# A change to a kernel

A Trainium2 kernel in raw Bass. Each change is traced through the code before it is run; then its result is given, and at the end why.

## The inputs

From the reference program:

~~~python
D_MODEL = 1024
BATCH = 1
SEQ = 512
DEPTH = 2
DEC_BATCH = 8
DEC_SEQ = 16
PAST_LEN = 256
CHUNK = 64
D_CONV = 512
N_CONV_HEADS = 8
CONV_WIDTH = 3
D_POOL = 512
POOL_WINDOWS = (2, 4, 8, 16)
N_POOL_GROUPS = len(POOL_WINDOWS)
POOL_GROUP = D_POOL // N_POOL_GROUPS
POOL_STATE = max(POOL_WINDOWS) - 1
D_MIX = D_CONV + D_POOL
D_IN = 3 * D_CONV + D_POOL
D_FF = 2816
N_MEM = 256
N_XHEADS = 4
XHEAD_DIM = D_MODEL // N_XHEADS
EPS = 1e-6
kernel_name = "hybrid_conv_pool_streaming_encoder_step"
_drawn_inputs = setup_inputs
def setup_inputs(seed: int = 0) -> dict:
    key = jax.random.key(seed)
    ks = jax.random.split(key, 24)
    nrm = lambda k, shape, s: jax.random.normal(k, shape, jnp.float32) * s
    return {
        "x_prompt": nrm(ks[0], (BATCH, SEQ, D_MODEL), 1.0),
        "x_sample": nrm(ks[1], (DEC_BATCH, DEC_SEQ, D_MODEL), 1.0),
        "mem_prompt": nrm(ks[2], (BATCH, N_MEM, D_MODEL), 1.0),
        "cache_mem_k": nrm(ks[3], (DEPTH, DEC_BATCH, N_MEM, N_XHEADS, XHEAD_DIM), 1.0),
        "cache_mem_v": nrm(ks[4], (DEPTH, DEC_BATCH, N_MEM, N_XHEADS, XHEAD_DIM), 1.0),
        "state_conv": nrm(ks[5], (DEPTH, DEC_BATCH, CONV_WIDTH - 1, D_CONV), 1.0),
        "state_pool": nrm(ks[6], (DEPTH, DEC_BATCH, POOL_STATE, D_POOL), 1.0),
        "ffn_norm": 1.0 + nrm(ks[7], (DEPTH, 2, D_MODEL), 0.05),
        "ffn_w_in": nrm(ks[8], (DEPTH, 2, D_MODEL, 2 * D_FF), D_MODEL ** -0.5),
        "ffn_w_out": nrm(ks[9], (DEPTH, 2, D_FF, D_MODEL), D_FF ** -0.5),
        "mix_norm": 1.0 + nrm(ks[10], (DEPTH, D_MODEL), 0.05),
        "mix_w_in": nrm(ks[11], (DEPTH, D_MODEL, D_IN), D_MODEL ** -0.5),
        "conv_w": nrm(ks[12], (DEPTH, CONV_WIDTH, D_CONV), CONV_WIDTH ** -0.5),
        "pool_w": nrm(ks[13], (DEPTH, N_POOL_GROUPS, POOL_GROUP, POOL_GROUP), POOL_GROUP ** -0.5),
        "pool_scale": 1.0 + nrm(ks[14], (DEPTH, D_POOL), 0.05),
        "mix_w_out": nrm(ks[15], (DEPTH, D_MIX, D_MODEL), D_MIX ** -0.5),
        "xattn_norm": 1.0 + nrm(ks[16], (DEPTH, D_MODEL), 0.05),
        "mem_norm": 1.0 + nrm(ks[17], (DEPTH, D_MODEL), 0.05),
        "xattn_wq": nrm(ks[18], (DEPTH, D_MODEL, D_MODEL), D_MODEL ** -0.5),
        "xattn_wkv": nrm(ks[19], (DEPTH, D_MODEL, 2 * D_MODEL), D_MODEL ** -0.5),
        "xattn_wo": nrm(ks[20], (DEPTH, D_MODEL, D_MODEL), D_MODEL ** -0.5),
        "final_norm": 1.0 + nrm(ks[21], (D_MODEL,), 0.05),
    }
def setup_inputs(seed=0):
    import zlib
    import numpy as np
    out = dict(_drawn_inputs(seed))
    spreads = {}
    factors = {'xattn_norm': 8.0}
    for name, (base, spread) in spreads.items():
        noise = np.random.default_rng([zlib.crc32(name.encode()), seed]).standard_normal(out[name].shape)
        drawn = base * np.exp(spread * noise) if base else spread * noise
        out[name] = __import__('jax').numpy.asarray(drawn.astype(out[name].dtype))
    for name, factor in factors.items():
        out[name] = (out[name] * factor).astype(out[name].dtype)
    return out
~~~

## The kernel

This version passes the check below. Parts that the changes do not touch are left out, as marked.

~~~python
import concourse.bass as bass
from concourse import mybir
from contextlib import ExitStack
D = 1024
P = 128
DEPTH = 2
TP, NB, TD = 512, 8, 16
T = TP + NB * TD
HT = T // 2
DC = 512
DFF = 2816
NMEM = 256
NH = 4
CW = 3
PS = 15
EPS = 1e-6
KC = D // P
GROUPS = (8, 8, 6)
GSTART = (0, 8, 16)
R_FFN, R_FINAL, R_GAINS, R_PSCALE, R_CONV = 0, 32, 40, 88, 96
N_PAR = 120
G_FFN, G_NEXT, G_MIX, G_ATT, G_MEM, G_PSCALE, G_CONV = (0, 8), 16, 24, 32, 40, 48, 52
N_FFN = 69
FFN_IN = (1, 25, 49)
FFN_OUT = (17, 41, 61)
M_P, M_SP = (2, 3, 6, 8), (7, 10)
M_C, M_V, M_B = (4, 5, 19, 20), (9, 11, 21, 22), (14, 16, 23, 25)
M_PW, M_SC = (12, 13, 17, 18), (15, 24)
M_OUT = 26
N_MIX = 34
A_Q = 1
A_KB, A_TK = (9, 10, 12, 14), (11, 13, 15, 17)
A_VB, A_S, A_TP, A_PV = (16, 19, 21, 22), (18, 20, 25, 26), (23, 24, 29, 30), (27, 28, 31, 32)
A_WO = 33
N_ATT = 41
I_FFN = (0, N_FFN + N_MIX + N_ATT)
I_MIX, I_ATT = N_FFN, N_FFN + N_MIX
N_LAYER = 2 * N_FFN + N_MIX + N_ATT
SHIFT = -N_LAYER % 4
N_PRO = 8
MIX_STEPS = [("P", 0), ("P", 1), ("C", 0), ("C", 1), ("P", 2), ("p", 0), ("P", 3), ("V", 0), ("p", 1), ("V", 1),
             ("W", 0), ("W", 1), ("B", 0), ("c", 0), ("B", 1), ("W", 2), ("W", 3), ("C", 2), ("C", 3), ("V", 2),
             ("V", 3), ("B", 2), ("c", 1), ("B", 3)]
ATT_STEPS = [("K", 0), ("K", 1), ("k", 0), ("K", 2), ("k", 1), ("K", 3), ("k", 2), ("V", 0), ("k", 3), ("S", 0),
             ("V", 1), ("S", 1), ("V", 2), ("V", 3), ("T", 0), ("T", 1), ("S", 2),
             ("S", 3), ("O", 0), ("O", 1), ("T", 2), ("T", 3), ("O", 2), ("O", 3)]
LATE = {("T", 2): ("V", 2), ("T", 3): ("V", 3)}
HID_Q = 38
HID_LAYER = 60
KEY_SLOTS, SCORE_SLOT, OUT_SLOT = (1, 0), 3, 2
H_FFN0, H_MIX, H_Q, H_KV, H_WO, H_FFN1 = 0, 68, 92, 100, 116, 124
PARAM_LOADS = 7
class Counts:
    def __init__(self, eng, sems, settled, settles=False):
        self.settled = settled
        self.eng, self.sems, self.n, self.last, self.settles = eng, sems, {}, None, settles
    def value(self, name, more=0):
        return self.n.get(name, 0) + more
    def take(self, name, n=1):
        self.n[name] = self.n.get(name, 0) + n
        self.eng.wait_ge(self.sems[name], self.value(name))
        if self.settles:
            self.settle()
    def settle(self):
        self.eng.sem_inc(self.settled, 1)
    def note(self, name, n=1):
        self.n[name] = self.n.get(name, 0) + n
    def did(self, name):
        self.note(name)
        self.last = name
    def own(self):
        if self.last:
            self.eng.wait_ge(self.sems[self.last], self.value(self.last))
def program(nc, x_prompt, x_sample, mem_prompt, cache_k, cache_v, state_conv, state_pool, ffn_norm,
# ... lines 75 to 78 left out
    ALU, ACT, AX = mybir.AluOpType, mybir.ActivationFunctionType, mybir.AxisListType
    ds = bass.ds
    ctx = ExitStack()
    with ctx:
        def sb(name, shape, dt=f32):
            return ctx.enter_context(nc.sbuf_tensor(name, shape, dt))
        xT = sb("xT", [P, KC, T])
        X = sb("X", [P, 2, KC, T], f32r)
        Xflat = X[:, :, :, :].rearrange("p a k t -> p (a k t)")
        H = sb("H", [P, 2, KC, T], f32r)
        Hf = H[:, :, :, :].bitcast(f32)
        raw = sb("raw", [P, 2, 2048])
        W = sb("W", [P, 2, 4, 1024], f32r)
        Mr = sb("Mr", [P, 2048], f32r)
        Mf = sb("Mf", [P, 7040])
# ... lines 94 to 103 left out
        small = sb("small", [P, 48])
        mem_rows = memT[:, :, :].rearrange("p k m -> p (k m)").rearrange("p (c d) -> p c d", c=2)
        gain_row = Mf[:, 5 * D:6 * D]
        psum = ctx.enter_context(nc.psum_tensor("psum", [P, 4096], f32))
        tmp = [Mf[:, i * T:(i + 1) * T] for i in range(4)]
        gate, val, sq = tmp[0:2], tmp[2:4], tmp[0:2]
        PX = PS + TP + NB * (PS + 16)
        UX = 2 + TP + NB * 18
# ... lines 112 to 116 left out
        pfx_conv = Mf[:, 5928:5992].rearrange("p (g b t) -> p g b t", g=4, t=2)
        kv_st = [Mf[:, 2560 + i * 512:2560 + (i + 1) * 512].rearrange("p (c f) -> p c f", c=2) for i in range(4)]
        prob = [Mf[:, 4608 + i * 1024:4608 + (i + 1) * 1024].rearrange("p (t m) -> p t m", t=4) for i in range(2)]
        qblk, pblk = Mf[:, 0:2176], Mf[:, 2176:4352]
        k_dec = [Mf[:, 4352 + i * 1024:4352 + (i + 1) * 1024] for i in range(2)]
        p_dec, o_dec = Mf[:, 6400:6656], Mf[:, 6656:6912]
        KTp = Xflat[:, 0:4096].rearrange("p (a k m) -> p a k m", a=2, k=KC)
        memx = Xflat[:, 4096:8192].rearrange("p (a k m) -> p a k m", a=2, k=KC)
        PT = [Xflat[:, 4096 + i * 2048:6144 + i * 2048].rearrange("p (a c t) -> p a c t", a=2, c=2) for i in range(2)]
        Vp = [Xflat[:, 8192:10240].rearrange("p (c f) -> p c f", c=2), Mr[:, :].rearrange("p (c f) -> p c f", c=2)]
        pw = Mr[:, 0:1024].rearrange("p (a g f) -> p a g f", a=2, g=4)
        names = """x_loaded0 x_loaded1 x_loaded2 x_loaded3 x_loaded4 x_copied counts_made mem_loaded rows_loaded misc_loaded consts raw_full0 raw_full1 w_hi w_ready item_ready
            item_done mem_sq mem_ms mem_rstd xn_hi x_sq xn_ready sq_added recip_done rstd_ready gate_silu hid_f32
            hid_hi hid_ready par_ready pw_hi pw_ready part_hi memx_ready exp_done prob_ready nmax_ready nmax_dec mem_scaled settled_sp settled_pool settled_act settled_dve settled_pe stage_free stage_sent
            kv_sent k_sent dec_zeroed k_turned k_copied scores_done q_placed dec_exp p_scaled p_turned p_placed
            raw_used o_copied o_turned o_hi o_placed a_step v_step gain_loaded ms_made ms_read y_turned y_made y_sent""".split()
        S = {n: ctx.enter_context(nc.semaphore(n)) for n in names}
        def slot_of(n):
            return (n + N_PRO + (SHIFT if n >= I_ATT + A_WO else 0)) % 4
        def bank(s, b, lo=0, hi=512):
            return psum[:, (2 * s + b) * 512 + lo:(2 * s + b) * 512 + hi]
        def slot(s):
            return psum[:, s * 1024:(s + 1) * 1024]
        def tok(s):
            return slot(s).rearrange("p (b t) -> p b t", b=2)[:, :, 0:HT]
        def two(ap):
            return ap.rearrange("p (b t) -> p b t", b=2)
        def samples(ap, off, n):
            return ap[:, off:off + NB * n].rearrange("p (b t) -> p b t", b=NB)
        def diag(blk, c):
            return blk[:, c * 1024:c * 1024 + 1152].rearrange("p (e s) -> p e s", s=144)[:, :, 0:16]
        def raw_half(h):
            return raw[:, (h // 2) % 2, :].rearrange("p (k n) -> p k n", n=256)[:, :, (h % 2) * P:(h % 2 + 1) * P]
        def w_half(a, h):
            return W[:, a, h % 4, :].rearrange("p (k n) -> p k n", n=P)
        def done_value(l, n):
            return l * N_LAYER + (N_PRO + n + 1)
        def hidden(a, q):
            return H[:, a, q, :] if isinstance(q, int) else H[:, a, ds(q, 1), :].rearrange("p a t -> p (a t)")
        def dec_cols(a, c, n):
            return (a[:, :, TP + n * 32:TP + (n + 1) * 32] if isinstance(n, int) else a[:, :, ds(n * 32 + TP, 32)])\
                .rearrange("p (h c) (b t) -> p c b h t", c=2, b=2)[:, c]
        block = ctx.enter_context(nc.Block())
        @block.sync
        def _(sp):
            c = Counts(sp, S, S["settled_sp"], True)
            sp.dma_start(mem_rows, mem_prompt[0].rearrange("(c p) d -> p c d", p=P)).then_inc(S["mem_loaded"], 16)
            for t in range(5):
                src = x_prompt[0, t * P:(t + 1) * P, :] if t < 4 else x_sample.rearrange("b t d -> (b t) d")
                sp.dma_start(Mf[:, t * D:(t + 1) * D], src).then_inc(S[f"x_loaded{t}"], 16)
            sp.wait_ge(S["x_loaded2"], 16)
            def load(u, ap, k=KC):
                sp.dma_start(raw[:, u, 0:k * 256].rearrange("p (k n) -> p k n", n=256),
                             ap.rearrange("a (k p) n -> p (a k) n", p=P)).then_inc(S[f"raw_full{u}"], 16)
                c.note(f"raw_full{u}", 16)
            def freed():
                c.take("w_ready", 2)
            def w_in(l, w, col):
                return ffn_w_in[ds(l, 1), w, :, ds(col, 256)]
            load(0, w_in(0, 0, 0))
            load(1, w_in(0, 0, DFF))
            def ffn_loads(l, w):
                for g, (k, g0) in enumerate(zip(GROUPS, GSTART)):
                    for i in range(1 if w == 0 and g == 0 else 0, k // 2):
                        for u in range(2):
                            freed()
                            load(u, w_in(l, w, i * 256 + (g0 * P + u * DFF)))
                    for i in range(0, 2):
                        for u in range(2):
                            freed()
                            load(u, ffn_w_out[ds(l, 1), w, g0 * P:(g0 + k) * P, ds(i * 512 + u * 256, 256)], k)
            def matrix_loads(l, m, pairs):
                for i in range(0, pairs):
                    for u in range(2):
                        freed()
                        load(u, m[ds(l, 1), :, ds(i * 512 + u * 256, 256)])
            def cached(cache, l, b, u):
                sp.dma_start(raw[:, u, :].rearrange("p (c d) -> p c d", c=2),
                             cache[ds(l, 1), ds(b, 1), :, :, :].rearrange("a b (c p) h d -> p (a b c) (h d)", p=P))\
                    .then_inc(S[f"raw_full{u}"], 16)
                c.note(f"raw_full{u}", 16)
# ... lines 198 to 235 left out
        def _(pool):
            c = Counts(pool, S, S["settled_pool"], True)
            nc.gpsimd.memset(ident[:, :], 0.0).then_inc(S["consts"], 1)
            pool.wait_ge(S["consts"], 1)
            nc.gpsimd.affine_select(out=ident[:, :], in_=ident[:, :], compare_op=ALU.not_equal, fill=1.0,
                                    base=0, pattern=[[-1, P]], channel_multiplier=1).then_inc(S["consts"], 1)
            nc.gpsimd.memset(onesd[:, :], 1.0 / D).then_inc(S["consts"], 1)
            for t in range(PS):
                nc.gpsimd.memset(invc[:, t:t + 1], 1.0 / (t + 1)).then_inc(S["counts_made"], 1)
            pool.wait_ge(S["mem_rstd"], 1)
            for i in range(2):
                nc.gpsimd.tensor_scalar(mem_rows[:, i, :], mem_rows[:, i, :], small[:, 2 + i:3 + i], None,
                                        ALU.mult).then_inc(S["mem_scaled"], 1)
            pool.sem_inc(S["stage_free"], 1)
            def sent(l, n, s_out, p_out, col, rows):
                def end(b):
                    return (b % 4 + 1) * (rows + 16)
                pool.wait_ge(S["item_done"], done_value(l, n))
                c.settle()
                for b in range(NB):
                    pool.dma_start(s_out[ds(l, 1), b, :, col:col + 256].rearrange("a t f -> (a t) f"),
                                   stage[end(b) - rows:end(b), b // 4, :]).then_inc(S["stage_sent"], 16)
                pool.dma_start(p_out[ds(l, 1), :, :, col:col + 256].rearrange("a b t f -> (a b t) f"),
                               stage[16 - rows:16, 2, :]).then_inc(S["stage_sent"], 16)
                c.take("stage_sent", 16 * (NB + 1))
                pool.sem_inc(S["stage_free"], 1)
            for l in range(0, DEPTH):
                for j in range(2):
                    sent(l, I_MIX + M_SP[j], pool_s_out, pool_p_out, j * 256, PS)
                for j in range(2):
                    sent(l, I_MIX + M_SC[j], conv_s_out, conv_p_out, j * 256, 2)
                pool.wait_ge(S["hid_ready"], l * HID_LAYER + HID_Q)
                c.settle()
                nc.gpsimd.memset(qblk, 0.0).then_inc(S["dec_zeroed"], 1)
                for items, out, i0 in ((A_KB, mem_k_out, 0), (A_VB, mem_v_out, 2)):
                    for h in range(NH):
                        pool.wait_ge(S["item_done"], done_value(l, I_ATT + items[h]))
                        c.settle()
                        pool.dma_start(out[ds(l, 1), 0, :, h, :].rearrange("a (c p) d -> p (a c) d", p=P),
                                       kv_st[i0 + h % 2]).then_inc(S["kv_sent"], 16)
                        c.take("kv_sent", 16)
                        pool.sem_inc(S["k_sent"], 1)
                nc.gpsimd.memset(pblk, 0.0).then_inc(S["dec_zeroed"], 1)
            pool.wait_ge(S["item_done"], done_value(DEPTH - 1, I_FFN[1]))
            pool.dma_start(gain_row, final_norm.partition_broadcast(P)).then_inc(S["gain_loaded"], 16)
        @block.scalar
        def _(act):
            c = Counts(act, S, S["settled_act"])
            def split(h):
                if h % 2 == 0:
                    c.take(f"raw_full{(h // 2) % 2}", 16)
                c.own()
                nc.scalar.activation(w_half(0, h), raw_half(h), ACT.Copy).then_inc(S["w_hi"], 1)
                c.did("w_hi")
            def hi_part(m, gcol):
                c.own()
                nc.scalar.activation(X[:, 0, m, :], xT[:, m, :], ACT.Copy, scale=parl[:, gcol + m:gcol + m + 1])\
                    .then_inc(S["xn_hi"], 1)
                c.did("xn_hi")
            def square(m):
                c.own()
                nc.scalar.activation(sqsum[:, :] if m == 0 else sq[m % 2], xT[:, m, :], ACT.Square)\
                    .then_inc(S["x_sq"], 1)
                c.did("x_sq")
            def norm_part(m, gcol):
                hi_part(m, gcol)
                square(m)
            def rms():
                c.take("item_ready")
                c.note("item_done")
                c.take("recip_done")
                c.own()
                nc.scalar.activation(rstd[:, :], sqsum[:, :], ACT.Sqrt).then_inc(S["rstd_ready"], 1)
                c.did("rstd_ready")
            def hidden_hi(out, v):
                c.take("hid_f32")
                c.own()
                nc.scalar.activation(out, v, ACT.Copy).then_inc(S["hid_hi"], 1)
                c.did("hid_hi")
# ... lines 315 to 317 left out
            for i in range(2):
                c.own()
                nc.scalar.activation(Mf[:, 5 * D:6 * D], mem_rows[:, i, :], ACT.Square,
                                     accum_out=small[:, i:i + 1]).then_inc(S["mem_sq"], 1)
                c.did("mem_sq")
            act.wait_ge(S["mem_ms"], 1)
            c.own()
            nc.scalar.activation(small[:, 2:4], small[:, 2:4], ACT.Sqrt).then_inc(S["mem_rstd"], 1)
            c.did("mem_rstd")
            for t in (1, 3):
# ... lines 328 to 361 left out
            def update(m, h, gcol=None, more=True):
                c.take("item_ready")
                c.take("item_done")
                if gcol is not None:
                    norm_part(m, gcol)
                if more:
                    split(h + 4)
# ... lines 369 to 386 left out
            for l in range(0, DEPTH):
# ... lines 388 to 424 left out
                def mem_hi():
                    for k in range(KC):
                        c.own()
                        nc.scalar.activation(memx[:, 0, k, :], memT[:, k, :], ACT.Copy,
                                             scale=parl[:, G_MEM + k:G_MEM + k + 1]).then_inc(S["part_hi"], 1)
                        c.did("part_hi")
# ... lines 431 to 441 left out
                def part_hi(out, in_):
                    c.own()
                    nc.scalar.activation(out, in_, ACT.Copy).then_inc(S["part_hi"], 1)
                    c.did("part_hi")
                h = H_KV
                for kind, e in ATT_STEPS:
# ... lines 448 to 452 left out
                    if kind == "V":
# ... lines 454 to 456 left out
                        nc.scalar.activation(kv_st[2 + e % 2], two(slot(s))[:, :, 0:256], ACT.Copy)\
                            .then_inc(S["a_step"], 1)
                        c.did("a_step")
                        part_hi(Vp[0][:, :, e * 256:(e + 1) * 256], two(slot(s))[:, :, 0:256])
                    if kind == "S":
                        c.take("nmax_ready")
                        for t in range(4):
# ... lines 464 to 466 left out
                            nc.scalar.activation(prob[e % 2][:, t, :], slot(s)[:, t * 256:(t + 1) * 256], ACT.Exp,
                                                 bias=small[:, o + t:o + t + 1], scale=1.0 / 16,
                                                 accum_out=small[:, o + 4 + t:o + 5 + t]).then_inc(S[last], 1)
                            c.did(last)
                    if kind == "T":
# ... lines 472 to 476 left out
                        split(h + 4)
                        split(h + 5)
                        h += 2
                c.take("dec_zeroed", 2)
                def copy_keys(first):
                    for j in range(4):
                        c.take("k_turned")
                        if not (first and j < 2):
                            c.take("scores_done")
                        c.own()
                        nc.scalar.activation(k_dec[j % 2], slot(KEY_SLOTS[j % 2]), ACT.Copy).then_inc(S["k_copied"], 1)
                        c.did("k_copied")
                def exps():
                    c.take("nmax_dec")
                    c.own()
                    nc.scalar.activation(p_dec, bank(SCORE_SLOT, 0, 0, 256), ACT.Exp, bias=small[:, 40:41], scale=1.0 / 16,
                                         accum_out=small[:, 41:42]).then_inc(S["dec_exp"], 1)
                    c.did("dec_exp")
                def output_hi(n):
                    c.take("o_turned")
                    for i in range(2):
                        c.own()
                        last = "o_hi" if i else "a_step"
                        nc.scalar.activation(dec_cols(H[:, 0], i, n),
                                             bank(OUT_SLOT, 0, i * P, (i + 1) * P).rearrange("p (b h t) -> p b h t", b=2, h=4),
                                             ACT.Copy).then_inc(S[last], 1)
                        c.did(last)
                copy_keys(True)
# ... lines 505 to 518 left out
            c.own()
            nc.scalar.activation(small[:, 0:5], small[:, 0:5], ACT.Sqrt).then_inc(S["rstd_ready"], 1)
            for t in range(5):
                act.wait_ge(S["y_made"], t + 1)
                dst = y_prompt[0, t * P:(t + 1) * P, :] if t < 4 else y_sample.rearrange("b t d -> (b t) d")
                act.dma_start(dst, Mf[:, t * D:(t + 1) * D]).then_inc(S["y_sent"], 16)
            act.wait_ge(S["y_sent"], 80)
        @block.vector
        def _(dve):
            c = Counts(dve, S, S["settled_dve"])
            TT = nc.vector.tensor_tensor
            def step(name="v_step"):
                c.own()
                c.did(name)
                return S[name]
            def split(h):
                c.take("w_hi")
                s = step("w_ready")
                TT(w_half(1, h), raw_half(h), w_half(0, h).bitcast(f32), ALU.subtract).then_inc(s, 1)
            def lo_only(m, gcol):
                c.take("xn_hi")
                s = step("xn_ready")
                nc.vector.scalar_tensor_tensor(out=X[:, 1, m, :], in0=xT[:, m, :],
                                               scalar=parl[:, gcol + m:gcol + m + 1],
                                               in1=X[:, 0, m, :].bitcast(f32), op0=ALU.mult,
                                               op1=ALU.subtract).then_inc(s, 1)
            def add_square(m):
                c.take("x_sq")
                if m:
                    s = step("sq_added")
                    TT(sqsum[:, :], sqsum[:, :], sq[m % 2], ALU.add).then_inc(s, 1)
            def lo_part(m, gcol):
                lo_only(m, gcol)
                add_square(m)
            def rms(n):
                s = step("item_done")
                nc.vector.tensor_scalar(two(sqsum[:, :]), tok(slot_of(n)), EPS, None, ALU.add).then_inc(s, 1)
                s = step("recip_done")
                nc.vector.reciprocal(sqsum[:, :], sqsum[:, :]).then_inc(s, 1)
            def scaled(out, n):
                s = step("item_done")
                TT(two(out), tok(slot_of(n)), two(rstd[:, :]), ALU.mult).then_inc(s, 1)
            def hidden_lo(chunk, v):
                c.take("hid_hi")
                s = step("hid_ready")
                TT(hidden(1, chunk), v, hidden(0, chunk).bitcast(f32), ALU.subtract).then_inc(s, 1)
# ... lines 565 to 601 left out
            def first_item(n):
                c.take("item_ready", 2)
                rms(n)
                c.take("rstd_ready")
# ... lines 606 to 621 left out
            def update(m, n, h, scale, gcol=None, more=True):
                c.take("item_ready")
                s = step("item_done")
                x = xT[:, m, :].rearrange("p a (b t) -> p (a b) t", b=2) if not isinstance(m, int) else two(xT[:, m, :])
                nc.vector.scalar_tensor_tensor(out=x, in0=tok(slot_of(n)), scalar=scale, in1=x, op0=ALU.mult,
                                               op1=ALU.add).then_inc(s, 1)
                if gcol is not None:
                    lo_part(m, gcol)
                if more:
                    split(h + 4)
# ... lines 632 to 650 left out
            for l in range(0, DEPTH):
# ... lines 652 to 661 left out
                I = I_MIX
# ... lines 663 to 671 left out
                def prefixed(ext, e, pfx, n):
                    s = step()
                    nc.vector.memset(ext[:, 0:n], 0.0).then_inc(s, 1)
                    s = step()
                    nc.vector.tensor_copy(samples(ext, n + TP, n + 16)[:, :, 0:n], pfx[:, e, :, :]).then_inc(s, 1)
# ... lines 677 to 712 left out
                def state_rows(n, rows):
                    c.take("stage_free")
                    s_ = slot_of(n)
                    s = step()
                    r = 4 * (rows + 16)
                    nc.vector.tensor_copy(stage[0:r, 0:2, :], two(bank(s_, 0))[0:r]).then_inc(s, 1)
                    s = step("item_done")
                    nc.vector.tensor_copy(stage[0:16, 2, :], bank(s_, 1, 0, 256)[0:16, :]).then_inc(s, 1)
                def conv(e):
# ... lines 722 to 730 left out
                    for k in range(CW):
# ... lines 732 to 735 left out
                        else:
                            nc.vector.scalar_tensor_tensor(out=t, in0=u[:, k:k + UX - 2], scalar=col, in1=t,
                                                           op0=ALU.mult, op1=ALU.add).then_inc(s, 1)
                def gated(e):
                    v, t = val[e % 2], taps[e % 2]
                    scaled(v, I + M_B[e])
                    s = step()
                    TT(v[:, 0:TP], v[:, 0:TP], t[:, 0:TP], ALU.mult).then_inc(s, 1)
                    s = step("hid_f32")
                    TT(samples(v, TP, 16), samples(v, TP, 16), samples(t, 2 + TP, 18)[:, :, 0:16],
                       ALU.mult).then_inc(s, 1)
                    hidden_lo(e, v)
                h = H_MIX
# ... lines 749 to 779 left out
                def place_queries(n):
                    for i in range(2):
                        s = step("q_placed" if i else "v_step")
                        TT(diag(qblk, i).rearrange("p (b h) t -> p b h t", b=2), dec_cols(Hf[:, 0], i, n),
                           dec_cols(Hf[:, 1], i, n), ALU.add).then_inc(s, 1)
                def mem_lo():
                    for k in range(KC):
                        c.take("part_hi")
                        s = step("memx_ready")
                        nc.vector.scalar_tensor_tensor(out=memx[:, 1, k, :], in0=memT[:, k, :],
                                                       scalar=parl[:, G_MEM + k:G_MEM + k + 1],
                                                       in1=memx[:, 0, k, :].bitcast(f32), op0=ALU.mult,
                                                       op1=ALU.subtract).then_inc(s, 1)
                I = I_ATT
# ... lines 794 to 803 left out
                def scale_probabilities(e):
                    o = 4 + 16 * (e % 2)
                    for t in range(4):
                        s = step("prob_ready" if t == 3 else "v_step")
                        nc.vector.tensor_scalar(prob[e % 2][:, t, :], prob[e % 2][:, t, :],
                                                small[:, o + 8 + t:o + 9 + t], None, ALU.mult).then_inc(s, 1)
                h = H_KV
                for kind, e in ATT_STEPS:
# ... lines 812 to 816 left out
                    if kind == "K":
                        if e >= 2:
                            c.take("k_sent")
                        s = step("item_done")
                        nc.vector.tensor_copy(kv_st[e % 2], two(slot(s_))[:, :, 0:256]).then_inc(s, 1)
                    elif kind == "k":
                        c.take("part_hi")
# ... lines 824 to 831 left out
                    elif kind == "S":
                        o = 4 + 16 * (e % 2)
                        s = step()
                        nc.vector.tensor_reduce(small[:, o + 12:o + 16], slot(s_).rearrange("p (t m) -> p t m", t=4),
                                                axis=AX.X, op=ALU.max).then_inc(s, 1)
                        s = step("nmax_ready")
                        nc.vector.tensor_scalar(small[:, o:o + 4], small[:, o + 12:o + 16], -1.0 / 16, None,
                                                ALU.mult).then_inc(s, 1)
                        if e % 2:
                            scale_probabilities(e - 1)
                        c.take("exp_done")
                        s = step("item_done")
                        nc.vector.reciprocal(small[:, o + 8:o + 12], small[:, o + 4:o + 8]).then_inc(s, 1)
                        if e % 2:
                            scale_probabilities(e)
                    elif kind == "T":
                        c.take("part_hi")
                        s = step("item_done")
                        TT(PT[e % 2][:, 1, :, :], two(slot(s_)), PT[e % 2][:, 0, :, :].bitcast(f32), ALU.subtract).then_inc(s, 1)
                    elif kind == "O":
                        c.take("part_hi")
# ... lines 853 to 857 left out
                        split(h + 5)
                        h += 2
                c.note("k_sent", 6)
                c.take("dec_zeroed")
                def maxima():
                    c.take("scores_done", 4)
                    s = step()
                    nc.vector.tensor_reduce(small[:, 43:44], bank(SCORE_SLOT, 0, 0, 256), axis=AX.X, op=ALU.max).then_inc(s, 1)
                    s = step("nmax_dec")
                    nc.vector.tensor_scalar(small[:, 40:41], small[:, 43:44], -1.0 / 16, None, ALU.mult)\
                        .then_inc(s, 1)
                def probabilities():
                    c.take("dec_exp")
                    s = step()
                    nc.vector.reciprocal(small[:, 42:43], small[:, 41:42]).then_inc(s, 1)
                    s = step("p_scaled")
                    nc.vector.tensor_scalar(p_dec, p_dec, small[:, 42:43], None, ALU.mult).then_inc(s, 1)
                def place_probabilities():
                    c.take("p_turned")
                    for i in range(2):
                        s = step("p_placed" if i else "v_step")
                        nc.vector.tensor_copy(diag(pblk, i), bank(SCORE_SLOT, 1, i * P, (i + 1) * P)
                                              .rearrange("p (e t) -> p e t", e=8)).then_inc(s, 1)
                def output_lo(n):
                    c.take("o_turned")
                    c.take("o_hi")
                    for i in range(2):
                        s = step("o_placed" if i else "v_step")
                        TT(dec_cols(H[:, 1], i, n), bank(OUT_SLOT, 0, i * P, (i + 1) * P)
                           .rearrange("p (b h t) -> p b h t", b=2, h=4), dec_cols(Hf[:, 0], i, n),
                           ALU.subtract).then_inc(s, 1)
                def copy_output():
                    c.take("raw_used", 2)
                    s = step("o_copied")
                    nc.vector.tensor_copy(o_dec, bank(OUT_SLOT, 1, 0, 256)).then_inc(s, 1)
                maxima()
                place_queries(1)
                probabilities()
# ... lines 896 to 914 left out
            s = step("ms_read")
            nc.vector.tensor_scalar(small[:, 0:5], bank(3, 0, 0, 5), EPS, None, ALU.add).then_inc(s, 1)
            s = step("ms_read")
            nc.vector.reciprocal(small[:, 0:5], small[:, 0:5]).then_inc(s, 1)
            c.take("rstd_ready")
            dve.wait_ge(S["gain_loaded"], 16)
            for t in range(5):
                dve.wait_ge(S["y_turned"], t + 1)
                s = step("y_made")
                nc.vector.scalar_tensor_tensor(out=Mf[:, t * D:(t + 1) * D], in0=slot(t % 4),
                                               scalar=small[:, t:t + 1], in1=gain_row, op0=ALU.mult,
                                               op1=ALU.mult).then_inc(s, 1)
        @block.tensor
        def _(pe):
            c = Counts(pe, S, S["settled_pe"])
            mm = nc.tensor.matmul
            def three_passes(outs, k, K, lhs, rhs):
                last = None
                for n, (a, b) in enumerate(((0, 0), (0, 1), (1, 0))):
                    for o, out in enumerate(outs):
                        last = mm(out, lhs(a, o), rhs(b, o), start=(k == 0 and n == 0), stop=(k == K - 1 and n == 2))
                return last
            def token_item(n, h, moving, K=KC, ready=None):
                c.take("item_done")
                c.take("w_ready")
                s = slot_of(n)
                for k in range(K):
                    if ready:
                        ready(k)
                    last = three_passes([bank(s, b, 0, HT) for b in range(2)], k, K,
                                        lambda a, o: w_half(a, h)[:, k, :],
                                        lambda a, o: moving[:, a, k, o * HT:(o + 1) * HT])
                last.then_inc(S["item_ready"], 1)
                c.note("item_ready")
            def norm_item(n):
                c.take("sq_added", 7)
                norm_sum(slot_of(n))
            def norm_sum(s):
                for b in range(2):
                    last = mm(bank(s, b, 0, HT), onesd[:, :], sqsum[:, b * HT:(b + 1) * HT], start=True, stop=True)
                last.then_inc(S["item_ready"], 1)
                c.note("item_ready")
            def turn(out, in_, k=P):
                return nc.tensor.transpose(out, in_, ident[0:k, 0:k])
            def chunk_ready(name):
                at = {}
                def ready(k):
                    at.setdefault(k, c.value(name, k + 1))
                    pe.wait_ge(S[name], at[k])
                return ready
# ... lines 965 to 983 left out
            def stage_first(n, h):
                c.take("item_done", 1)
                xn = chunk_ready("xn_ready")
                token_item(n + 1, h, X[:, :, :, :], ready=xn)
                c.note("xn_ready", KC)
                norm_item(n)
            def four(n, h, moving, K=KC, ready=None):
                for m in range(4):
                    token_item(n + m, h + m, moving, K, ready if m == 0 else None)
# ... lines 993 to 1010 left out
            for l in range(0, DEPTH):
# ... lines 1012 to 1022 left out
                def state_item(n, ext, n0, after):
                    c.take("item_done")
                    pe.wait_ge(S[after[0]], after[1])
                    s = slot_of(n)
                    r = 4 * (n0 + 16)
                    for j in range(2):
                        for i in range(2):
                            turn(bank(s, 0, i * 256 + j * P, i * 256 + (j + 1) * P)[0:r],
                                 ext[j][:, n0 + TP + i * r:n0 + TP + (i + 1) * r])
                        last = turn(bank(s, 1, j * P, (j + 1) * P)[0:16, :], ext[j][:, n0 + TP - 16:n0 + TP])
                    last.then_inc(S["item_ready"], 1)
                    c.note("item_ready")
# ... lines 1035 to 1055 left out
                def y_ready(k):
                    if k < 4:
                        ya(k)
                    elif k == 4:
                        pe.wait_ge(S["item_done"], done_value(l, I + M_PW[3]))
# ... lines 1061 to 1063 left out
                I = I_ATT
# ... lines 1065 to 1121 left out
                def turn_keys(j):
                    if j % 2 == 0:
                        c.take(f"raw_full{j // 2}", 16)
                    for k in range(4):
                        for m in range(2):
                            f = (j % 2) * 4 + k
                            last = turn(slot(KEY_SLOTS[j % 2])[:, k * 256 + m * P:k * 256 + (m + 1) * P],
                                        raw[:, j // 2, m * D + f * P:m * D + (f + 1) * P])
                    last.then_inc(S["k_turned"], 1)
                    c.note("k_turned")
                def score(j):
                    c.take("k_copied")
                    for k in range(4):
                        f = (j % 2) * 4 + k
                        e = (j // 2) * 4 + f // 2
                        blk = (f % 2) * 1024 + e * P
                        last = mm(bank(SCORE_SLOT, 0, 0, 256), qblk[:, blk:blk + P], k_dec[j % 2][:, k * 256:(k + 1) * 256],
                                  start=(j == 0 and k == 0), stop=(j == 3 and k == 3))
                    last.then_inc(S["scores_done"], 1)
                    c.note("scores_done")
                def turn_probabilities():
                    c.take("p_scaled")
                    for m in range(2):
                        last = turn(bank(SCORE_SLOT, 1, m * P, (m + 1) * P), p_dec[:, m * P:(m + 1) * P])
                    last.then_inc(S["p_turned"], 1)
                    c.note("p_turned")
                def output():
                    c.take("p_placed")
                    for b in range(2):
                        c.take(f"raw_full{b}", 16)
                        for hd in range(NH):
                            e = b * NH + hd
                            for m in range(2):
                                last = mm(bank(OUT_SLOT, 1, 0, 256), pblk[:, m * 1024 + e * P:m * 1024 + (e + 1) * P],
                                          raw[:, b, m * D + hd * 256:m * D + (hd + 1) * 256],
                                          start=(e == 0 and m == 0), stop=(e == 7 and m == 1))
                        last.then_inc(S["raw_used"], 1)
                        c.note("raw_used")
                def turn_output():
                    c.take("o_copied")
                    for i in range(2):
                        last = turn(bank(OUT_SLOT, 0, i * P, (i + 1) * P), o_dec[:, i * P:(i + 1) * P])
                    last.then_inc(S["o_turned"], 1)
                    c.note("o_turned")
# ... lines 1166 to 1224 left out
def parameter_rows(ffn_norm, mix_norm, xattn_norm, mem_norm, pool_scale, conv_w, final_norm):
    yield R_FFN, ffn_norm.rearrange("l w (m p) -> (l w m) p", p=P)
    yield R_FINAL, final_norm.rearrange("(m p) -> m p", p=P)
    for r, gains in zip(range(R_GAINS, R_PSCALE, 2 * KC), (mix_norm, xattn_norm, mem_norm)):
        yield r, gains.rearrange("l (m p) -> (l m) p", p=P)
    yield R_PSCALE, pool_scale.rearrange("l (m p) -> (l m) p", p=P)
    yield R_CONV, conv_w.rearrange("l k (j p) -> (l k j) p", p=P)
INPUTS = ["x_prompt", "x_sample", "mem_prompt", "cache_mem_k", "cache_mem_v", "state_conv", "state_pool", "ffn_norm",
          "ffn_w_in", "ffn_w_out", "mix_norm", "mix_w_in", "conv_w", "pool_w", "pool_scale", "mix_w_out",
          "xattn_norm", "mem_norm", "xattn_wq", "xattn_wkv", "xattn_wo", "final_norm"]
OUTPUTS = [(1, TP, D), (NB, 16, D), (DEPTH, 1, NMEM, NH, 256), (DEPTH, 1, NMEM, NH, 256), (DEPTH, 1, 2, DC),
           (DEPTH, 1, PS, DC), (DEPTH, NB, 2, DC), (DEPTH, NB, PS, DC)]
def kernel(**inputs):
# ... lines 1238 to 1242 left out
    for name in INPUTS:
        a = np.ascontiguousarray(inputs[name])
        arrays[f"in_{name}"] = a
        args.append(nc.dram_tensor(f"in_{name}", a.shape, mybir.dt.from_np(a.dtype), kind="ExternalInput").ap())
    for i, shape in enumerate(OUTPUTS):
        args.append(nc.dram_tensor(f"out_{i}", shape, mybir.dt.float32, kind="ExternalOutput").ap())
# ... lines 1249 to 1252 left out
~~~

## The check

Each version is built for the chip and then run in the instruction-level simulator with its race detector on. The run must end, and the outputs must be finite and agree with the reference within bounds. A version can fail by a data race, a semaphore race, a deadlock, NaN or inf, wrong values, a read of memory that it has not written, or a refusal by the build. The simulator fills memory that was never written with NaN and refuses most reads of bytes that still belong to an earlier tile.

## Change 1, to the kernel above

~~~diff
--- before.py
+++ after.py
@@ -117,9 +117,11 @@
         pfx_conv = Mf[:, 5928:5992].rearrange("p (g b t) -> p g b t", g=4, t=2)
         kv_st = [Mf[:, 2560 + i * 512:2560 + (i + 1) * 512].rearrange("p (c f) -> p c f", c=2) for i in range(4)]
         prob = [Mf[:, 4608 + i * 1024:4608 + (i + 1) * 1024].rearrange("p (t m) -> p t m", t=4) for i in range(2)]
-        qblk, pblk = Mf[:, 0:2176], Mf[:, 2176:4352]
+        qcol = Mf[:, 0:512].rearrange("p (c e s) -> p c e s", c=2, s=32)
+        pcol = Mf[:, 512:1024].rearrange("p (b m s) -> p b m s", b=2, m=2)
         k_dec = [Mf[:, 4352 + i * 1024:4352 + (i + 1) * 1024] for i in range(2)]
-        p_dec, o_dec = Mf[:, 6400:6656], Mf[:, 6656:6912]
+        p_dec = Mf[:, 6400:6912].rearrange("p (b m) -> p b m", b=2)
+        o_dec = Mf[:, 1536:2048]
         KTp = Xflat[:, 0:4096].rearrange("p (a k m) -> p a k m", a=2, k=KC)
         memx = Xflat[:, 4096:8192].rearrange("p (a k m) -> p a k m", a=2, k=KC)
         PT = [Xflat[:, 4096 + i * 2048:6144 + i * 2048].rearrange("p (a c t) -> p a c t", a=2, c=2) for i in range(2)]
@@ -143,8 +145,6 @@
             return ap.rearrange("p (b t) -> p b t", b=2)
         def samples(ap, off, n):
             return ap[:, off:off + NB * n].rearrange("p (b t) -> p b t", b=NB)
-        def diag(blk, c):
-            return blk[:, c * 1024:c * 1024 + 1152].rearrange("p (e s) -> p e s", s=144)[:, :, 0:16]
         def raw_half(h):
             return raw[:, (h // 2) % 2, :].rearrange("p (k n) -> p k n", n=256)[:, :, (h % 2) * P:(h % 2 + 1) * P]
         def w_half(a, h):
@@ -156,6 +156,8 @@
         def dec_cols(a, c, n):
             return (a[:, :, TP + n * 32:TP + (n + 1) * 32] if isinstance(n, int) else a[:, :, ds(n * 32 + TP, 32)])\
                 .rearrange("p (h c) (b t) -> p c b h t", c=2, b=2)[:, c]
+        def turned_output(i):
+            return bank(OUT_SLOT, 0).rearrange("p (b c h t) -> p b c h t", b=2, c=2, h=4)[:, :, i, :, 0:16]
         block = ctx.enter_context(nc.Block())
         @block.sync
         def _(sp):
@@ -266,7 +268,7 @@
                     sent(l, I_MIX + M_SC[j], conv_s_out, conv_p_out, j * 256, 2)
                 pool.wait_ge(S["hid_ready"], l * HID_LAYER + HID_Q)
                 c.settle()
-                nc.gpsimd.memset(qblk, 0.0).then_inc(S["dec_zeroed"], 1)
+                nc.gpsimd.memset(Mf[:, 0:512], 0.0).then_inc(S["dec_zeroed"], 1)
                 for items, out, i0 in ((A_KB, mem_k_out, 0), (A_VB, mem_v_out, 2)):
                     for h in range(NH):
                         pool.wait_ge(S["item_done"], done_value(l, I_ATT + items[h]))
@@ -275,7 +277,7 @@
                                        kv_st[i0 + h % 2]).then_inc(S["kv_sent"], 16)
                         c.take("kv_sent", 16)
                         pool.sem_inc(S["k_sent"], 1)
-                nc.gpsimd.memset(pblk, 0.0).then_inc(S["dec_zeroed"], 1)
+                pool.sem_inc(S["dec_zeroed"], 1)
             pool.wait_ge(S["item_done"], done_value(DEPTH - 1, I_FFN[1]))
             pool.dma_start(gain_row, final_norm.partition_broadcast(P)).then_inc(S["gain_loaded"], 16)
         @block.scalar
@@ -488,17 +490,20 @@
                         c.did("k_copied")
                 def exps():
                     c.take("nmax_dec")
-                    c.own()
-                    nc.scalar.activation(p_dec, bank(SCORE_SLOT, 0, 0, 256), ACT.Exp, bias=small[:, 40:41], scale=1.0 / 16,
-                                         accum_out=small[:, 41:42]).then_inc(S["dec_exp"], 1)
-                    c.did("dec_exp")
+                    for b in range(2):
+                        c.own()
+                        last = "dec_exp" if b else "a_step"
+                        nc.scalar.activation(p_dec[:, b, :], bank(SCORE_SLOT, 0, b * 256, (b + 1) * 256), ACT.Exp,
+                                             bias=small[:, 40 + b:41 + b], scale=1.0 / 16,
+                                             accum_out=small[:, 42 + b:43 + b]).then_inc(S[last], 1)
+                        c.did(last)
                 def output_hi(n):
                     c.take("o_turned")
                     for i in range(2):
                         c.own()
                         last = "o_hi" if i else "a_step"
                         nc.scalar.activation(dec_cols(H[:, 0], i, n),
-                                             bank(OUT_SLOT, 0, i * P, (i + 1) * P).rearrange("p (b h t) -> p b h t", b=2, h=4),
+                                             turned_output(i),
                                              ACT.Copy).then_inc(S[last], 1)
                         c.did(last)
                 copy_keys(True)
@@ -780,7 +785,7 @@
                 def place_queries(n):
                     for i in range(2):
                         s = step("q_placed" if i else "v_step")
-                        TT(diag(qblk, i).rearrange("p (b h) t -> p b h t", b=2), dec_cols(Hf[:, 0], i, n),
+                        TT(qcol[:, i, :, 0:16].rearrange("p (b h) t -> p b h t", b=2), dec_cols(Hf[:, 0], i, n),
                            dec_cols(Hf[:, 1], i, n), ALU.add).then_inc(s, 1)
                 def mem_lo():
                     for k in range(KC):
@@ -862,34 +867,33 @@
                 def maxima():
                     c.take("scores_done", 4)
                     s = step()
-                    nc.vector.tensor_reduce(small[:, 43:44], bank(SCORE_SLOT, 0, 0, 256), axis=AX.X, op=ALU.max).then_inc(s, 1)
+                    nc.vector.tensor_reduce(small[:, 46:48], two(bank(SCORE_SLOT, 0)), axis=AX.X, op=ALU.max).then_inc(s, 1)
                     s = step("nmax_dec")
-                    nc.vector.tensor_scalar(small[:, 40:41], small[:, 43:44], -1.0 / 16, None, ALU.mult)\
+                    nc.vector.tensor_scalar(small[:, 40:42], small[:, 46:48], -1.0 / 16, None, ALU.mult)\
                         .then_inc(s, 1)
                 def probabilities():
                     c.take("dec_exp")
                     s = step()
-                    nc.vector.reciprocal(small[:, 42:43], small[:, 41:42]).then_inc(s, 1)
-                    s = step("p_scaled")
-                    nc.vector.tensor_scalar(p_dec, p_dec, small[:, 42:43], None, ALU.mult).then_inc(s, 1)
+                    nc.vector.reciprocal(small[:, 44:46], small[:, 42:44]).then_inc(s, 1)
+                    for b in range(2):
+                        s = step("p_scaled" if b else "v_step")
+                        nc.vector.tensor_scalar(p_dec[:, b, :], p_dec[:, b, :], small[:, 44 + b:45 + b], None,
+                                                ALU.mult).then_inc(s, 1)
                 def place_probabilities():
                     c.take("p_turned")
-                    for i in range(2):
-                        s = step("p_placed" if i else "v_step")
-                        nc.vector.tensor_copy(diag(pblk, i), bank(SCORE_SLOT, 1, i * P, (i + 1) * P)
-                                              .rearrange("p (e t) -> p e t", e=8)).then_inc(s, 1)
+                    s = step("p_placed")
+                    nc.vector.tensor_copy(Mf[:, 512:1024], bank(SCORE_SLOT, 1)).then_inc(s, 1)
                 def output_lo(n):
                     c.take("o_turned")
                     c.take("o_hi")
                     for i in range(2):
                         s = step("o_placed" if i else "v_step")
-                        TT(dec_cols(H[:, 1], i, n), bank(OUT_SLOT, 0, i * P, (i + 1) * P)
-                           .rearrange("p (b h t) -> p b h t", b=2, h=4), dec_cols(Hf[:, 0], i, n),
+                        TT(dec_cols(H[:, 1], i, n), turned_output(i), dec_cols(Hf[:, 0], i, n),
                            ALU.subtract).then_inc(s, 1)
                 def copy_output():
                     c.take("raw_used", 2)
                     s = step("o_copied")
-                    nc.vector.tensor_copy(o_dec, bank(OUT_SLOT, 1, 0, 256)).then_inc(s, 1)
+                    nc.vector.tensor_copy(o_dec, bank(OUT_SLOT, 1)).then_inc(s, 1)
                 maxima()
                 place_queries(1)
                 probabilities()
@@ -1124,42 +1128,41 @@
                         c.take(f"raw_full{j // 2}", 16)
                     for k in range(4):
                         for m in range(2):
-                            f = (j % 2) * 4 + k
+                            f = k * 2 + j % 2
                             last = turn(slot(KEY_SLOTS[j % 2])[:, k * 256 + m * P:k * 256 + (m + 1) * P],
                                         raw[:, j // 2, m * D + f * P:m * D + (f + 1) * P])
                     last.then_inc(S["k_turned"], 1)
                     c.note("k_turned")
                 def score(j):
                     c.take("k_copied")
-                    for k in range(4):
-                        f = (j % 2) * 4 + k
-                        e = (j // 2) * 4 + f // 2
-                        blk = (f % 2) * 1024 + e * P
-                        last = mm(bank(SCORE_SLOT, 0, 0, 256), qblk[:, blk:blk + P], k_dec[j % 2][:, k * 256:(k + 1) * 256],
-                                  start=(j == 0 and k == 0), stop=(j == 3 and k == 3))
+                    b, half = j // 2, j % 2
+                    for hd in range(NH):
+                        last = mm(bank(SCORE_SLOT, 0, b * 256, (b + 1) * 256)[hd * 32:(hd + 1) * 32],
+                                  qcol[:, half, b * NH + hd, :], k_dec[half][:, hd * 256:(hd + 1) * 256],
+                                  start=(half == 0), stop=(half == 1))
                     last.then_inc(S["scores_done"], 1)
                     c.note("scores_done")
                 def turn_probabilities():
                     c.take("p_scaled")
-                    for m in range(2):
-                        last = turn(bank(SCORE_SLOT, 1, m * P, (m + 1) * P), p_dec[:, m * P:(m + 1) * P])
+                    for i in range(4):
+                        last = turn(bank(SCORE_SLOT, 1, i * P, (i + 1) * P), p_dec[:, i // 2, (i % 2) * P:(i % 2 + 1) * P])
                     last.then_inc(S["p_turned"], 1)
                     c.note("p_turned")
                 def output():
                     c.take("p_placed")
                     for b in range(2):
                         c.take(f"raw_full{b}", 16)
-                        for hd in range(NH):
-                            e = b * NH + hd
-                            for m in range(2):
-                                last = mm(bank(OUT_SLOT, 1, 0, 256), pblk[:, m * 1024 + e * P:m * 1024 + (e + 1) * P],
+                        for m in range(2):
+                            for hd in range(NH):
+                                last = mm(bank(OUT_SLOT, 1, b * 256, (b + 1) * 256)[hd * 32:(hd + 1) * 32],
+                                          pcol[:, b, m, hd * 32:(hd + 1) * 32],
                                           raw[:, b, m * D + hd * 256:m * D + (hd + 1) * 256],
-                                          start=(e == 0 and m == 0), stop=(e == 7 and m == 1))
+                                          start=(m == 0), stop=(m == 1))
                         last.then_inc(S["raw_used"], 1)
                         c.note("raw_used")
                 def turn_output():
                     c.take("o_copied")
-                    for i in range(2):
+                    for i in range(4):
                         last = turn(bank(OUT_SLOT, 0, i * P, (i + 1) * P), o_dec[:, i * P:(i + 1) * P])
                     last.then_inc(S["o_turned"], 1)
                     c.note("o_turned")
~~~

### Trace

1. Hunks in order.
- Views: `qblk`, `pblk` become `qcol` (Mf 0:512) and `pcol` (512:1024). `p_dec` grows to 6400:6912 and `o_dec` moves to 1536:2048.
- `diag` goes; `turned_output(i)` views bank 0 of OUT_SLOT 2.
- Pool: the first memset shrinks to Mf 0:512; the second becomes `pool.sem_inc(S["dec_zeroed"], 1)`.
- ACT: `exps` has two halves, with `small` 40..43; `output_hi` reads the new view.
- DVE: `place_queries`, `maxima` (46:48), `probabilities` (44:46), `place_probabilities`, `output_lo` and `copy_output` change.
- PE: `turn_keys` regroups chunks; `score` and `output` write 32-partition slices; both turn helpers make four transposes.

2. Query layout. `qcol` has dims c=2, e=8, s=32, so 2*8*32 = 512 columns. `place_queries` writes `qcol[:, i, :, 0:16]`, with e = b*4+h. `dec_cols` gives p, b, h, t for feature chunk h*2+c, and both sides are [128, 2, 4, 16]. Who writes columns 16:32 of each block? The Pool memset of 0:512, once per layer, and nothing else writes there before the scores. Pair 1 overwrites only 0:16, so the padding remains zero.

3. Key chunks. `f = k * 2 + j % 2`. For j=0, f = 0, 2, 4, 6; for j=1, f = 1, 3, 5, 7; j=2 and j=3 repeat for the second batch element in raw 1. Slot column k*256+m*128 thus holds head k, half j%2, keys m*128 onward. `score` uses `k_dec[half][:, hd*256:(hd+1)*256]` against `qcol[:, half, b*NH+hd, :]`. The half is the same feature half on both sides, so the contraction matches.

4. Score accumulation. Could one start flag destroy another sum? For j=0, four matmuls with start write partitions 0:32, 32:64, 64:96 and 96:128, columns 0:256. The Trainium skill's PSUM page confines the clear to one bank and the quadrants written, and these are four quadrants. For j=1 each accumulates and stops. For j=2 the start clears bits across the bank in that quadrant, including columns 0:256, but those sums closed at j=1 and only bits are cleared. The j=3 bits for columns 256:512 were set at j=2. Each sum is right.

5. Operand legality. Each stationary operand is [128, 32], each moving operand [128, 256], and each output starts at 0, 32, 64 or 96. The TensorE page allows these starts as column tiles. The contraction uses all 128 rows, so there are no competing row tiles. An output stays in one bank. Padding keeps whole quadrants written.

6. Softmax. `two(bank(SCORE_SLOT, 0))` is [128, 2, 256], and the reduce gives [128, 2] in 46:48. That is inside the 48 columns of `small`. `exps` reads bias 40 and 41 and writes sums 42 and 43; the reciprocal fills 44:46. The prompt path ends at column o+16 = 36 for o=20, so nothing overlaps. Padding rows score 0, exponentiate to 1 and sum to 256: finite.

7. Completion chain of `exps` and `probabilities`. The first half increments `a_step`, then `c.own()` waits on it, and the second increments `dec_exp`. DVE takes `dec_exp`, which therefore covers both. The two scalings similarly end in `p_scaled` after a wait on `v_step`. One `p_scaled` increment per pair remains, so the counts agree with PE.

8. Probability placement. Four transposes put b=i//2, m=i%2 at column i*128 of SCORE bank 1. The copy of 512 columns fills Mf 512:1024, whose view orders b, m, s with s=128. `pcol[:, b, m, hd*32:(hd+1)*32]` selects that head's rows. All bytes are written before `p_placed`; no zeroing of `pcol` is needed.

9. Output matmul. For b=0, m=0 starts the four quadrants and m=1 finishes them; b=1 then uses columns 256:512. The moving operand at m*D + hd*256 is that head's value block. The old zero blocks are unnecessary because each head now has its own rows. `o_dec` copies all 512 columns. The four transposes give columns (b, c, row), and `turned_output` splits row into h=4, t=32 and keeps 0:16. Its [128, 2, 4, 16] shape matches `dec_cols`, with index i as the half in both.

10. Memory overlap. Does `o_dec` at 1536:2048 collide with `val`, 1280:2560? Query use of `val` ends before Pool's wait for `hid_ready` at `l * HID_LAYER + HID_Q`, and DVE itself writes `o_dec` later. Later users follow PE's item results. `pcol` lies in `sq` (0:1280); ACT's later square in `update` follows `c.take("item_ready")`, hence PE's reads. `kv_st` starts at 2560, away from both. The extra 6656:6912 of `p_dec` replaces the old `o_dec` area, beyond `prob`, which ends at 6656.

11. PSUM reuse. Bank numbers are unchanged; only columns widen. ACT reads SCORE bank 0 before `dec_exp`, and PE gets `p_scaled` before turning into bank 1. `raw_used` gates `copy_output`, then `o_copied` gates the transposes into OUT bank 0. The `pcol` rewrite of the next pair follows `p_turned`, which PE issues after the previous `output`; PE completes matmuls in order by the TensorE page.

12. The removed memset. `dec_zeroed` gets two increments a layer: one on memset completion, one from `pool.sem_inc`. ACT takes two: 2 in layer 0, 4 in layer 1. The second follows `c.take("kv_sent", 16)`, so k_dec[0], at 4352:5376, may overwrite kv_st[3], at 4096:4608, after its DMA. No count is lost, so there is no deadlock.

13. Could DVE's one-count wait be met by the second increment before the memset finishes? The PSUM page warns that a sequencer-only instruction waits only for dispatch. Between the two Pool instructions stand eight item waits and eight DMA completions, but none reads the memset's increment. Strictly, no printed wait orders them. Whether `sem_inc` is sequencer-only or follows engine completion is not settled by the printed code; the memset is short (512 columns) and eight DMA round trips intervene. This remains a possible semaphore complaint, not a certain failure. ACT's two-count wait needs both increments in any case.

14. Engine operands: GpSimd touches only SBUF, the DVE and ACT accesses to PSUM are fp32, and no DVE instruction takes two PSUM inputs. `conv`, `pooled` and `kv_item` are partly left out and are not changed by the diff.

15. Weighing: layouts, accumulation and buffer lifetimes close. The riskiest new access is DVE's write into `qcol` beside the Pool memset, ordered by `c.take("dec_zeroed")`, with the mixed increment of step 13 as residual doubt. The likeliest forecast is that the check passes, with a semaphore race as the alternative.

Verdict before the run: it passes the check (chance of passing: 69 in 100).

### Result

The version failed with a semaphore race.

~~~text
SemaphoreRace: DVE (I-5277) waits for semaphore $149 dec_zeroed >= 1, which can be met by Pool (I-812) (incremented it to 1) and also by Pool (I-861) (incremented it to 2): on hardware the wait may pass after either.
~~~

## Trying a fix

Step 13 found this. In the message, I-812 is Pool's first memset and I-861 the bare `pool.sem_inc(S["dec_zeroed"], 1)`; DVE's wait at 1 accepts either. The repair orders the second increment after the first: Pool takes the memset's count before it increments.

~~~diff
--- before.py
+++ after.py
@@ -278,5 +278,7 @@
                         c.take("kv_sent", 16)
                         pool.sem_inc(S["k_sent"], 1)
+                c.take("dec_zeroed")
                 pool.sem_inc(S["dec_zeroed"], 1)
+                c.note("dec_zeroed")
             pool.wait_ge(S["item_done"], done_value(DEPTH - 1, I_FFN[1]))
             pool.dma_start(gain_row, final_norm.partition_broadcast(P)).then_inc(S["gain_loaded"], 16)
~~~

Pool now waits for 1 in layer 0 and 3 in layer 1, each reached by that layer's memset alone, so the bare increment comes after the count that DVE needs. Pool waits only on its own earlier instruction, so no cycle arises, and the totals of 2 and 4 stay. The remaining risk is a fault hidden behind this one, in the regrouped matmuls or the widened buffers; it weighs less than the repair. Chance of passing: 83 in 100.

The patched version passed the check.

The pass confirms that the wait before the bare increment closes the reported race and that the check finds no further fault; the patched version was not run on a chip. This is a cure: the second increment now needs the memset's completion. No part of the change is given up; Pool gains a wait and, through `take`, an increment of `settled_pool` in each layer. In the printed lines `stage_free` and `k_sent` get only bare increments, so the slip does not recur there. In layer 1 the memset brings the count to 3 on top of layer 0's two increments. That DVE needs 3 in layer 1 rests on a left-out take.

## Why change 1 failed

The Trainium skill's PSUM page supplies the rule: semaphore operations run on the sequencer, which waits only for earlier instructions to be dispatched, so a bare `sem_inc` says nothing about a memset before it when no wait that shows the memset complete and no drain stands between them. In the passing kernel both increments rode on Pool memsets, whose queue that page calls strict FIFO.

On a chip, a late memset could erase placed queries, but it would have to outlast eight DMA round trips; harm was not run and remains unclear.

The trace in hindsight. Step 13 asked the right question and then dropped it: "Whether `sem_inc` is sequencer-only or follows engine completion is not settled by the printed code". The PSUM page, cited in that very step, names semaphore operations as sequencer-only. The step then leaned on duration ("the memset is short"), which is no order, after finding that "no printed wait orders them".

Step 12 counted totals only; a correct total does not say which increment supplies the first count. Step 15 was also wrong to let `c.take("dec_zeroed")` order the `qcol` write: in the failing version either increment could meet the layer's first take. The printed DVE take, which stands after the `ATT_STEPS` loop, is probably the second of the layer, since the call of `maxima()` that follows it already waits for scores of placed queries; the first likely stands in left-out lines.

To carry over. When an increment attached to an engine instruction becomes a bare `sem_inc` on the same semaphore, check every wait below the total: unless the bare increment is ordered after that wait, or after the completion whose increment the wait counts, either may supply the first count.
